# A change to a kernel

A Trainium2 kernel in raw Bass. Each change is traced through the code before it is run; then its result is given, and at the end why.

## The inputs

From the reference program:

~~~python
D_MODEL = 1024
BATCH = 1
SEQ = 256
DEPTH = 2
CHUNK = 64
N_MIXERS = 2
MLSTM_HEADS = 4
MLSTM_DK = 128
MLSTM_DV = 256
CONV_W = 4
POOL_WINDOWS = (2, 4, 8, 16)
POOL_GROUPS = 4
POOL_GW = D_MODEL // POOL_GROUPS
MEM_LEN = 256
XATTN_HEADS = 4
XATTN_HD = D_MODEL // XATTN_HEADS
D_FF = 4 * D_MODEL
N_A = (DEPTH + 1) // 2
N_B = DEPTH // 2
ALPHA = (2 * DEPTH) ** 0.25
BETA = (8 * DEPTH) ** -0.25
LN_EPS = 1e-5
DEPTH_2 = 1
N_DIFF_HEADS = 4
DIFF_HEAD_DIM = 64
DIFF_WIDTH = N_DIFF_HEADS * 2 * DIFF_HEAD_DIM
N_MLA_HEADS = 4
MLA_NOPE_DIM = 128
MLA_ROPE_DIM = 64
MLA_QK_DIM = MLA_NOPE_DIM + MLA_ROPE_DIM
MLA_V_DIM = 128
MLA_Q_RANK = 384
MLA_KV_RANK = 256
MLA_WIDTH = N_MLA_HEADS * MLA_V_DIM
MIX_WIDTH = DIFF_WIDTH + MLA_WIDTH
IN_WIDTH = 3 * DIFF_WIDTH + MLA_Q_RANK + MLA_KV_RANK + MLA_ROPE_DIM
IN_SPLITS = [DIFF_WIDTH, 2 * DIFF_WIDTH, 3 * DIFF_WIDTH,
             3 * DIFF_WIDTH + MLA_Q_RANK, 3 * DIFF_WIDTH + MLA_Q_RANK + MLA_KV_RANK]
N_MOD = 6
EPS = 1e-6
def setup_inputs(seed=0):
    out = dict(first_inputs(seed))
    for name, value in second_inputs(seed + 1).items():
        if name != "x":
            out[name + "_2"] = value
    return out
def setup_inputs(seed=0):
    import zlib
    import numpy as np
    out = dict(_drawn_inputs(seed))
    spreads = {}
    factors = {'mlstm_norm_g': 8.0,
     'pool_scale': 8.0,
     'mlp_b1': 6.071,
     'mlp_b2': 3.276,
     'lambda_q1_2': 3.104,
     'g_q_lat_2': 4.933}
    for name, (base, spread) in spreads.items():
        noise = np.random.default_rng([zlib.crc32(name.encode()), seed]).standard_normal(out[name].shape)
        drawn = base * np.exp(spread * noise) if base else spread * noise
        out[name] = __import__('jax').numpy.asarray(drawn.astype(out[name].dtype))
    for name, factor in factors.items():
        out[name] = (out[name] * factor).astype(out[name].dtype)
    return out
~~~

## The kernel

This version passes the check below. Parts that the changes do not touch are left out, as marked.

~~~python
import math
from contextlib import ExitStack
import numpy as np
import concourse.bass as bass
from concourse import mybir
F32 = mybir.dt.float32
F32R = mybir.dt.float32r
ACT = mybir.ActivationFunctionType
ALU = mybir.AluOpType
AX = mybir.AxisListType.X
ALPHA = 4 ** 0.25
LN_EPS = 1e-5
EPS = 1e-6
NEG = -1e30
NR = 4
NS = 4
CH = 2048
# ... lines 18 to 20 left out
C_LNG, C_LNB, C_B1, C_NG, C_C = 32, 80, 128, 192, 200
# ... lines 22 to 24 left out
    def __init__(self, sem):
        self.sem, self.at, self.n = sem, {}, 0
    def add(self, key):
        self.n += 1
        assert self.at.setdefault(key, self.n) == self.n, key
        return self.sem
    def __getitem__(self, key):
        assert key in self.at or not Count.known, key
        return self.sem, self.at.get(key, 1)
class Steps:
    def __init__(self, sem):
        self.sem, self.n = sem, 0
    def add(self):
        self.n += 1
        return self.sem
    def now(self):
        return self.sem, self.n
class Dry:
    def then_inc(self, sem, by=1):
        return self
# ... lines 45 to 48 left out
    def rows(w, k0, nk, c0, c1):
        return w[k0 * 128:(k0 + nk) * 128, c0:c1].rearrange("(k p) c -> p k c", p=128)
    def add(name, src, a, b):
        out.append((name, src, a, b))
# ... lines 53 to 107 left out
def on_dve(t, q):
    return q % 2 == 1 and (t == 1 or q == 1)
# ... lines 110 to 112 left out
    part = lambda a: o[:, :, a:a + 128].rearrange("p k (h c) -> p k h c", h=2)
# ... lines 114 to 117 left out
def build_program(nc, I, out):
    ctx = ExitStack()
    with ctx:
        def sb(name, shape, dt=F32):
            return ctx.enter_context(nc.sbuf_tensor(name, shape, dt))
        def sem(name):
            return ctx.enter_context(nc.semaphore(name))
        counts = []
        def count(name):
            counts.append(Count(sem(name)))
            return counts[-1]
        RAW = [sb(f"raw{i}", [128, CH]) for i in range(NR)]
        WH = [sb(f"wh{i}", [128, CH], F32R) for i in range(NS)]
        WL = [sb(f"wl{i}", [128, CH], F32R) for i in range(NS)]
        X = sb("X", [128, 2, 1024])
        U = sb("U", [128, 2, 1024])
        S = sb("S", [128, 8, 256])
        XH = sb("XH", [128, 8, 256], F32R)
        XL = sb("XL", [128, 8, 256], F32R)
        KV = sb("KV", [128, 4096])
        AR = sb("AR", [128, 8800])
        FHT = sb("FHT", [128, 1280], F32R)
        FLT = sb("FLT", [128, 1280], F32R)
        FH = [FHT[:, 512 * i:512 * i + 512] for i in range(2)]
        FL = [FLT[:, 512 * i:512 * i + 512] for i in range(2)]
        BV = [sb(f"bv{i}", [128, 1024]) for i in range(2)]
        IDN = sb("IDN", [128, 128])
        PC = sb("PC", [128, 278])
        SM = sb("SM", [128, 352])
        BN = sb("BN", [128, 2, 16])
        YB = [ctx.enter_context(nc.psum_tensor(f"YB{i}", [128, 512], F32)) for i in range(4)]
        WB = [ctx.enter_context(nc.psum_tensor(f"WB{i}", [128, 512], F32)) for i in range(4)]
        sm_at = {}
        def cols(key, n):
            if key not in sm_at:
                a = max((b for _, b in sm_at.values()), default=0)
                sm_at[key] = (a, a + n)
                assert a + n <= 352
            a, b = sm_at[key]
            return SM[:, a:b]
# ... lines 158 to 186 left out
        MOD = AR[:, 0:6144]
# ... lines 188 to 212 left out
        TR = BV[1][:, 256:384].rearrange("p (n t c) -> p n t c", n=2, t=2)
        LB = BV[1][:, 640:896].rearrange("p (n c) -> p n c", n=4)
        LAM = cols("lam", 4)
        JX = {"mix": [KV[:, 2048:3072], KV[:, 3072:4096]]}
# ... lines 217 to 222 left out
        M = {chunks[n][0]: m for m, n in enumerate(mms)}
        s_raw = [sem(f"raw_in{i}") for i in range(NR)]
        landed = lambda n: (s_raw[n % NR], 16 * (n // NR + 1))
        ends, freed, bank_of, bv_of = {}, {}, {}, {}
        d_idn, d_rows, d_gates, d_tab, d_mem, d_mod, d_wm, d_tb, d_lam, d_out0, d_out1 = (
            sem("in_" + n) for n in "idn rows gates tab mem mod wm tb lam out0 out1".split())
        d_x = [sem(f"in_x{t}") for t in range(2)]
        d_bv = [sem(f"in_bv{n}") for n in range(2)]
        w_hi, w_lo, w_ada, w_pool = (count(n) for n in "w_hi w_lo w_ada w_pool".split())
        pe_turn, pe_front, pe_mlstm, pe_rows, pe_xa, pe_mlp, pe_pool, pe_mod, pe_mix, pe_ffn = (
            count("pe_" + n) for n in "turn front mlstm rows xa mlp pool mod mix ffn".split())
        act_front, act_mlstm, act_y, act_ln, act_xa, act_mlp, act_pool, act_mod, act_mix, act_ffn = (
# ... lines 235 to 242 stand in the diff
            def bank(key):
                i = used[0] % 4
                used[0] += 1
                if holder[i] is not None:
                    e.wait_ge(*freed.get(holder[i], (dve_own, 1)))
# ... lines 248 to 285 left out
            def rows(stage, j, names, xs, first, last, free=None, amid=None):
                ms = [M[n] for n in names]
                for t in range(2):
# ... lines 289 to 291 left out
                    for i, (nb, n) in enumerate(order):
# ... lines 293 to 300 left out
                        if last and n == len(ms) - 1:
                            f.then_inc(pe_rows.add((stage, t, nb)))
                if not last:
                    f.then_inc(pe_rows.add((stage, j)))
                for m in ms:
# ... lines 306 to 321 stand in the diff
                for f in range(2):
# ... lines 323 to 325 left out
                p.then_inc(cnt.add(key))
            def turn(key, src, ks, cnt):
                W = bank(key)
                for n, k in enumerate(ks):
                    f = e.transpose(W[:, 128 * n:128 * n + 128], src(k), IDN[:, :])
                f.then_inc(cnt.add(key))
# ... lines 332 to 397 left out
            def keys(j):
                m, W = M["mk", j], bank(("mk", j))
                for f in range(2):
                    p = fm(m, 8, 256, 128 * f, W[:, 256 * f:256 * f + 256],
                           hi=mt_hi if j == f == 0 else None, lo=mt_lo if j == f == 0 else None)
                p.then_inc(pe_mlstm.add(("mk", j)))
                ends[m] = pe_mlstm["mk", j]
# ... lines 405 to 415 left out
            def head_c(h):
# ... lines 417 to 419 left out
                for t in range(2):
                    Y = YB[(2 * h + t) % 4]
# ... lines 422 to 425 left out
                    else:
# ... lines 427 to 435 stand in the diff
            head_a(2)
            head_c(1)
            keys(3)
# ... lines 439 to 444 left out
            def y(j):
                return ((YH, YL, 2 * j) if j < 2 else (XH, XL, 2 * j)) + (
                    lambda t, k: e.wait_ge(*act_y["y", t, j // 2]), lambda t, k: e.wait_ge(*dve_y["y", t, j // 2]))
# ... lines 448 to 450 left out
            panel("mv", 1, pe_mlstm)
# ... lines 452 to 474 stand in the diff
                    for f in range(2):
# ... lines 476 to 490 left out
                def turned(h):
# ... lines 492 to 508 left out
                def x(h):
                    return (XH, XL, 2 * h, lambda t, k: e.wait_ge(*act_xa["o", i, h]),
                            lambda t, k: e.wait_ge(*dve_xa["o", i, h]))
                def free(t, nb):
                    return act_xa["ct", i, nb] if t == 0 else dve_ln["u", s, t, nb]
                s_ = f"wo{i}"
# ... lines 515 to 527 left out
                turned(2)
                rows(s_, 0, [("wo", i, 0)], [x(0)], True, False, free)
                values(2)
# ... lines 531 to 537 stand in the diff
                            lambda t, k: e.wait_ge(*dve_mlp["h", i, j]))
                def free(t, nb):
                    return act_mlp["ct", i, nb] if t == 0 else dve_ln["u", s, t, nb]
# ... lines 541 to 563 left out
            ws = [bank(("pool", n)) for n in range(4)]
# ... lines 565 to 572 stand in the diff
                                     start=True, stop=True)
# ... lines 574 to 580 left out
                for g in range(4):
# ... lines 582 to 594 stand in the diff
                    c = 24 * n + k
                    p = e.matmul(o[:, 2 * k:2 * k + 2], MOD[:, 128 * c:128 * c + 128], ONE[:, 0:2], start=True, stop=True)
                p.then_inc(pe_mod.add(("mc", n)))
            def late():
                e.wait_ge(*w_ada[N["ada", 7, 2]])
                e.wait_ge(*dve_mod["one"])
                modulation(0, bank("mod"))
            mlp(1, "11", late)
# ... lines 603 to 609 stand in the diff
                             ).then_inc(pe_mod.add(("g", n, h)))
            e.wait_ge(*act_mod["g", 0, 0])
            modulation(1, YB[0])
            def latent(name, width, Y, t, free, amid=None):
                e.wait_ge(*free)
                for kh in range(2):
                    m = M[name, kh]
                    new = name == "kl"
                    p = tm(m, 4, width, 0, width, Y[:, 0:width], t, 4 * kh, kh == 0, kh == 1,
                           hi=ln_hi("mix", t, 4 * kh) if new else None, lo=ln_lo("mix", t, 4 * kh) if new else None,
                           amid=amid if kh == 1 else None)
# ... lines 621 to 738 left out
            def xo(b):
                if b < 2:
                    hi = lambda t, k: e.wait_ge(*act_mix["xd", b])
                    lo = lambda t, k: e.wait_ge(*dve_mix["xd", b])
                else:
                    hi = lambda t, k: e.wait_ge(*act_mix["mo", 2 * b - 4 + k])
                    lo = lambda t, k: e.wait_ge(*dve_mix["mo", 2 * b - 4 + k])
                return XH, XL, 2 * b, hi, lo
            def mixed(n):
# ... lines 748 to 755 stand in the diff
                     "c": diff_v, "d": diff_o, "e": mla_s, "f": mla_t, "g": mla_v, "r": mixed}
# ... lines 757 to 763 stand in the diff
                    p = fm(m, 8, 256, 128 * f, W[:, 256 * f:256 * f + 256])
                p.then_inc(pe_ffn.add((name, j)))
                ends[m] = pe_ffn[name, j]
            def down(js):
                def free(t, nb):
                    return dve_mix["gated", 1, nb] if t else dve_ffn["u", 0] if nb else act_ffn["g", 0]
# ... lines 770 to 784 left out
        def scalar(e):
# ... lines 786 to 867 left out
            def keys(j):
                hi_to(M["mk", j] + 3)
                W = bank_of.get(("mk", j), WB[0])
                e.wait_ge(*pe_mlstm["mk", j])
                e.copy(KT[:, 2 * j:2 * j + 2, :], halves(W[:, :])).then_inc(act_mlstm.add(("mk", j)))
                freed["mk", j] = act_mlstm["mk", j]
# ... lines 874 to 922 left out
            def norm(s, g, b, between):
                for t in range(2):
                    tk = slice(128 * t, 128 * t + 128)
                    for q in range(4):
# ... lines 927 to 933 left out
                        f.then_inc(act_ln.add(("s", s, t, q)))
                        freed["ln", s, t, q] = act_ln["s", s, t, q]
                        e.wait_ge(*act_ln["s", s, t, q])
                        e.copy(XH[:, 2 * q:2 * q + 2, tk], S[:, 2 * q:2 * q + 2, tk]
                               ).then_inc(act_ln.add(("hi", s, t, q)))
# ... lines 939 to 947 stand in the diff
                    e.wait_ge(*{"wq": pe_xa, "w1": pe_mlp}[name[0]][("pair",) + name])
                    e.copy(CT[n], YB[n][:, :]).then_inc(cnt.add(("ct", i, n)))
            def xattn(i):
# ... lines 951 to 968 left out
                def turned(h):
                    W = bank_of.get(("xt", i, h), WB[0])
                    e.wait_ge(*pe_xa["t", i, h])
                    if h > 0:
                        e.wait_ge(*pe_xa["v", i, h - 1])
                    e.copy(PT, W[:, :]).then_inc(act_xa.add(("pt", i, h)))
                    freed["xt", i, h] = act_xa["pt", i, h]
                def values(h):
                    W = bank_of.get(("xv", i, h), WB[0])
                    e.wait_ge(*pe_xa["v", i, h])
                    e.copy(XH[:, 2 * h:2 * h + 2, :], halves(W[:, :])).then_inc(act_xa.add(("o", i, h)))
                pair_out([("wq", i, 0), ("wq", i, 1)], act_xa, i)
                q(0)
# ... lines 982 to 991 stand in the diff
# ... lines 992 to 1000 left out
            def mlp(i, R0):
                pair_out([("w1", i, 0), ("w1", i, 1)], act_mlp, i)
# ... lines 1003 to 1012 stand in the diff
                                         bias=PC[:, c:c + 1])
                    p.then_inc(act_mlp.add(("r", i, j)))
# ... lines 1015 to 1023 stand in the diff
            ln(0, 1, M["wo", 0, 3] + 3)
            mlp(0, TMP)
# ... lines 1026 to 1035 left out
            ln(1, 1, M["wo", 1, 3] + 3)
# ... lines 1037 to 1050 stand in the diff
                hi_to(M["w2", 1, 15] + 4)
# ... lines 1052 to 1058 left out
            def latent(name, t, dst, n):
                W, w = YB[{"kl": 2, "ql": 0}[name] + t], cols((name, t), 2)
                e.wait_ge(*pe_mix[name, t])
                e.copy(dst, W[:, 0:dst.shape[1]])
                if name == "ql":
                    e.wait_ge(*act_mix["kl", t])
                e.activation(V2[:, t, 0:n], W[:, 0:n], ACT.Square, accum_out=w[:, 0:1]).then_inc(act_mix.add((name, t)))
# ... lines 1066 to 1225 left out
        def vector(e):
            at, steps_ = [0, 0], Steps(dve_own)
            def step(f):
                f.then_inc(steps_.add())
                e.wait_ge(*steps_.now())
# ... lines 1231 to 1409 left out
            def evac(s, t, q, g, b):
                tk = slice(128 * t, 128 * t + 128)
                W = bank_of.get(("ln", s, t, q), WB[0])
                e.wait_ge(*pe_turn["ln", s, t, q])
                for n, k in enumerate((2 * q, 2 * q + 1)):
                    p = e.tensor_scalar(S[:, k, tk], W[:, 128 * n:128 * n + 128], g(k), b(k), ALU.mult, ALU.add)
                p.then_inc(dve_ln.add(("s", s, t, q)))
# ... lines 1417 to 1491 stand in the diff
                def scores(h):
                    W, w = bank_of.get(("xs", i, h), WB[0]), cols(("xs", i, h), 6)
# ... lines 1494 to 1520 left out
                lo_to(M["wo", i, 1] + 3)
# ... lines 1522 to 1550 stand in the diff
                tk = slice(128 * t, 128 * t + 128)
                for g in range(4):
                    W = bank_of.get(("pool", g), WB[0])
                    e.wait_ge(*act_pool[t, g])
# ... lines 1555 to 1575 stand in the diff
            def modulation_out(n, o):
                a, g = 16 * n, (C_GM, C_GF)[n]
                e.wait_ge(*pe_mod["mc", n])
                e.tensor_copy(MC[:, a:a + 16], o[:, 0:32].rearrange("p (n a) -> p n a", a=2)[:, :, 0]
                              ).then_inc(dve_mod.add(("mcc", n)))
                e.wait_ge(*dve_mod["mcc", n])
                e.scalar_tensor_tensor(MC[:, a + 8:a + 16], MC[:, a + 8:a + 16], 1.0, PC[:, g:g + 8],
                                       ALU.add, ALU.mult).then_inc(dve_mod.add(("mc", n)))
            def late():
# ... lines 1585 to 1620 stand in the diff
                e.tensor_reduce(LAM[:, 0:2], LB[:, 0:2, :], AX, ALU.add).then_inc(dve_mix.add("lam1"))
# ... lines 1622 to 1624 left out
            def latent(name, t, dst, n):
                w = cols((name, t), 2)
                e.wait_ge(*po_mix[name, t])
                e.tensor_scalar(dst[:, 0:n], dst[:, 0:n], w[:, 1:2], None, ALU.mult).then_inc(dve_mix.add((name, t)))
# ... lines 1629 to 1639 left out
            def rotary(_):
                cs, sn = TR[:, 0], TR[:, 1]
# ... lines 1642 to 1747 left out
            def gated(rows, cnt, n, t, h):
                cs = slice(512 * h, 512 * h + 512)
                e.wait_ge(*pe_rows[rows, t, h])
# ... lines 1751 to 1757 stand in the diff
                n = j % 2
# ... lines 1759 to 1781 left out
            gi, g_in = bv_of.get("final", (0, (d_bv[0], 16)))
            for t in range(2):
                for h in range(2):
                    gated("down", dve_ffn, 1, t, h)
                e.wait_ge(*po_ln["r", "out", t])
# ... lines 1787 to 1793 stand in the diff
            def step(f):
                f.then_inc(steps_.add())
                e.wait_ge(*steps_.now())
            def bvec(name, src):
# ... lines 1798 to 1804 left out
            def rsqrt(o, x, sem_):
                e.tensor_tensor(o, x, MH[:, 0:o.shape[1]], ALU.pow).then_inc(sem_)
# ... lines 1807 to 1820 left out
            def ln_stats(s, ts=(0, 1)):
                for t in ts:
                    e.wait_ge(*dve_ln["var", s, t])
                    rsqrt(BN[:, t, 14:15], BN[:, t, 13:14], po_ln.add(("r", s, t)))
            def layer_norm(i, j):
                s = f"{i}{j}"
# ... lines 1827 to 1857 stand in the diff
            p = N["pool",]
# ... lines 1859 to 1864 left out
            users[n] = w_pool["scaled"]
# ... lines 1866 to 1872 stand in the diff
            bvec(("g", "12"), I["ln_g"][1, 2])
            bvec(("b", "12"), I["ln_b"][1, 2])
# ... lines 1875 to 1898 left out
        def sync(e):
# ... lines 1900 to 1927 left out
                e.dma_start(dst, src).then_inc(d_rows, 16)
# ... lines 1929 to 1935 stand in the diff
                    for k, x in enumerate(("q1", "q2", "k1", "k2")):
# ... lines 1937 to 2000 left out
~~~

## The check

Each version is built for the chip and then run in the instruction-level simulator with its race detector on. The run must end, and the outputs must be finite and agree with the reference within bounds. A version can fail by a data race, a semaphore race, a deadlock, NaN or inf, wrong values, a read of memory that it has not written, or a refusal by the build. The simulator fills memory that was never written with NaN and refuses most reads of bytes that still belong to an earlier tile.

## Change 1, to the kernel above

~~~diff
--- before.py
+++ after.py
@@ -235,8 +235,8 @@
             count("act_" + n) for n in "front mlstm y ln xa mlp pool mod mix ffn".split())
         dve_zero, dve_front, dve_mlstm, dve_y, dve_ln, dve_xa, dve_mlp, dve_pool, dve_mod, dve_mix, dve_ffn = (
             count("dve_" + n) for n in "zero front mlstm y ln xa mlp pool mod mix ffn".split())
-        po_front, po_mlstm, po_ln, po_x, po_mod, po_mix = (
-            count("po_" + n) for n in "front mlstm ln x mod mix".split())
+        po_front, po_mlstm, po_ln, po_mod, po_mix = (
+            count("po_" + n) for n in "front mlstm ln mod mix".split())
         act_own, dve_own, po_own = (sem(n + "_own") for n in ("act", "dve", "po"))
         def tensor(e):
             used, holder = [0], [None] * 4
@@ -306,16 +306,34 @@
                     ends[m] = pe_rows[(stage, 1, 1) if last else (stage, j)]
             def pair(s, names, cnt, free):
                 ms = [M[n] for n in names]
-                for t in range(2):
-                    for n, m in enumerate(ms):
-                        if t == 0:
-                            e.wait_ge(*free(n))
-                        f = tm(m, 8, 256, 0, 256, YB[n][:, 256 * t:256 * t + 256], t, 0, True, True,
-                               hi=ln_hi(s, t) if n == 0 else None, lo=ln_lo(s, t) if n == 0 else None,
-                               amid=(lambda: ln_turn(s, 1)) if t == 0 and n == 1 else None)
-                        if t == 1:
-                            f.then_inc(cnt.add(("pair",) + names[n]))
-                            ends[m] = cnt[("pair",) + names[n]]
+                def part(n, t, w, x, ks, wait=None, start=False, stop=False):
+                    for k in ks:
+                        if wait:
+                            wait(k)
+                        f = e.matmul(YB[n][:, 256 * t:256 * t + 256], x[:, k, 128 * t:128 * t + 128],
+                                     w[ms[n] % NS][:, 256 * k:256 * k + 256], start=start and k == 0,
+                                     stop=stop and k == 7)
+                    return f
+                def first(n, t):
+                    hi = ln_hi(s, t) if n == 0 else None
+                    e.wait_ge(*w_hi[ms[n]])
+                    part(n, t, WH, XH, range(4), hi, start=True)
+                    e.wait_ge(*w_lo[ms[n]])
+                    part(n, t, WL, XH, range(4))
+                    part(n, t, WH, XH, range(4, 8), hi)
+                    part(n, t, WL, XH, range(4, 8))
+                for n in range(2):
+                    e.wait_ge(*free(n))
+                    first(n, 0)
+                part(0, 0, WH, XL, range(8), ln_lo(s, 0), stop=True)
+                ln_turn(s, 1, 0)
+                part(1, 0, WH, XL, range(8), stop=True)
+                ln_turn(s, 1, 1)
+                for n in range(2):
+                    first(n, 1)
+                    key = ("pair",) + names[n]
+                    part(n, 1, WH, XL, range(8), ln_lo(s, 1) if n == 0 else None, stop=True).then_inc(cnt.add(key))
+                    ends[ms[n]] = cnt[key]
             def turn_pair(key, src, ready, cnt):
                 W = bank(key)
                 e.wait_ge(*ready)
@@ -427,9 +445,9 @@
                         e.matmul(Y[:, 0:258], C[:, 128:256], V1[:, 0, h, :], start=True, stop=False)
                         p = e.matmul(Y[:, 0:258], C[:, 256:384], V1[:, 1, h, :], start=False, stop=True)
                     p.then_inc(pe_mlstm.add(("c", h, t)))
-            keys(0)
             head_a(0)
             head_a(1)
+            keys(0)
             keys(1)
             head_c(0)
             keys(2)
@@ -452,23 +470,33 @@
             rows("wout", 0, [("wout", 0)], [y(0)], True, False, lambda t, nb: dve_y["u", 2 + t, nb])
             y_turn(1)
             rows("wout", 1, [("wout", 1)], [y(1)], False, False)
-            def ln_turn(s, t):
-                for q in range(4):
-                    if q % 2 == 0:
-                        e.wait_ge(*dve_ln["z", s, t, q // 2])
-                    turn(("ln", s, t, q), lambda k: U[:, t, 128 * k:128 * k + 128], (2 * q, 2 * q + 1), pe_turn)
+            def by_row(s):
+                return s not in ("mix", "ffn")
+            def ln_turn(s, t, h):
+                if by_row(s):
+                    e.wait_ge(*dve_ln["x", s, t, h])
+                    turn(("ln", s, t, h), lambda k: X[:, t, 128 * k:128 * k + 128], range(4 * h, 4 * h + 4), pe_turn)
+                else:
+                    e.wait_ge(*dve_ln["z", s, t, h])
+                    for q in (2 * h, 2 * h + 1):
+                        turn(("ln", s, t, q), lambda k: U[:, t, 128 * k:128 * k + 128], (2 * q, 2 * q + 1), pe_turn)
             def ln_hi(s, t, k0=0):
                 def wait(k):
-                    if (k0 + k) % 2 == 0:
-                        q = (k0 + k) // 2
-                        e.wait_ge(*(dve_ln if on_dve(t, q) else act_ln)["hi", s, t, q])
+                    k = k0 + k
+                    if by_row(s):
+                        if k % 4 == 0:
+                            e.wait_ge(*act_ln["hi", s, t, k // 4])
+                    elif k % 2 == 0:
+                        e.wait_ge(*(dve_ln if on_dve(t, k // 2) else act_ln)["hi", s, t, k // 2])
                 return wait
             def ln_lo(s, t, k0=0):
+                n = 4 if by_row(s) else 2
                 def wait(k):
-                    if (k0 + k) % 2 == 0:
-                        e.wait_ge(*dve_ln["lo", s, t, (k0 + k) // 2])
+                    if (k0 + k) % n == 0:
+                        e.wait_ge(*dve_ln["lo", s, t, (k0 + k) // n])
                 return wait
-            rows("wout", 2, [("wout", 2), ("wout", 3)], [y(2), y(3)], False, True, amid=lambda: ln_turn("00", 0))
+            rows("wout", 2, [("wout", 2), ("wout", 3)], [y(2), y(3)], False, True, amid=lambda: ln_turn("00", 0, 0))
+            ln_turn("00", 0, 1)
             def xattn(i, s, after):
                 def q(h):
                     m, W = M["wq", i, h], bank(("xq", i, h))
@@ -531,7 +559,8 @@
                 turned(3)
                 rows(s_, 1, [("wo", i, 1)], [x(1)], False, False)
                 values(3)
-                rows(s_, 2, [("wo", i, 2), ("wo", i, 3)], [x(2), x(3)], False, True, amid=lambda: ln_turn(after, 0))
+                rows(s_, 2, [("wo", i, 2), ("wo", i, 3)], [x(2), x(3)], False, True, amid=lambda: ln_turn(after, 0, 0))
+                ln_turn(after, 0, 1)
             def mlp(i, s, late=None):
                 def x(j):
                     return (halves(FH[j % 2]), halves(FL[j % 2]), 0, lambda t, k: e.wait_ge(*act_mlp["h", i, j]),
@@ -565,8 +594,9 @@
             e.wait_ge(d_wm, 16)
             m = M["pool",]
             for t in range(2):
-                e.wait_ge(*dve_ln["x", "02", t])
                 for k in range(8):
+                    if k % 4 == 0:
+                        e.wait_ge(*dve_ln["x", "02", t, k // 4])
                     o = ws[k // 2][:, 256 * (k % 2):256 * (k % 2) + 256]
                     if t == 0:
                         p = e.matmul(o[:, 0:128], X[:, 0, 128 * k:128 * k + 128], wm(k // 2, 0, 128),
@@ -582,13 +612,14 @@
                     if g % 2 == 0:
                         e.wait_ge(*dve_ln["u", "02", t, g // 2])
                     if t == 1 and g == 3:
-                        ln_turn("10", 0)
+                        ln_turn("10", 0, 0)
                     p = tm(m, 2, 256, 512 * g, 512 * g + 256, YB[2 * t + g // 2][:, 256 * (g % 2):256 * (g % 2) + 256],
                            t, 2 * g, True, True, hi=lambda k: e.wait_ge(*act_pool[t, g]),
                            lo=lambda k: e.wait_ge(*dve_pool[t, g]))
                     if g % 2:
                         p.then_inc(pe_rows.add(("pool", t, g // 2)))
             ends[m] = pe_rows["pool", 1, 1]
+            ln_turn("10", 0, 1)
             xattn(1, "10", "11")
             def modulation(n, o):
                 for k in range(16):
@@ -603,7 +634,8 @@
             for n in range(2):
                 for h in range(2):
                     if n == h == 1:
-                        ln_turn("mix", 0)
+                        ln_turn("mix", 0, 0)
+                        ln_turn("mix", 0, 1)
                     e.wait_ge(*dve_ln["u", "12", n, h])
                     src = (2048, 5120)[n] + 512 * h
                     e.matmul(YB[2 * n + h][:, :], ONE, MOD[:, src:src + 512], start=True, stop=True
@@ -748,8 +780,11 @@
                 j = (0, 2, 1, 3)[n]
                 rows("wout2", n, [("wout2", j)], [xo(j)], n == 0, False,
                      (lambda t, nb: (act_mix["dv", nb] if t == 0 else act_mix["kl", nb])) if n == 0 else None)
+            def turn_mix():
+                ln_turn("mix", 1, 0)
+                ln_turn("mix", 1, 1)
             latent("kl", 320, YB[2], 0, act_mod["g", 1, 0])
-            latent("ql", 384, YB[0], 0, dve_mod["mc", 1], lambda: ln_turn("mix", 1))
+            latent("ql", 384, YB[0], 0, dve_mod["mc", 1], turn_mix)
             latent("kl", 320, YB[3], 1, act_mod["g", 1, 1])
             latent("ql", 384, YB[1], 1, act_mod["g", 0, 1])
             steps = {"k": dqk, "l": latents, "z": rope_key, "v": dv, "u": kv_up, "q": q_up, "a": diff_s, "b": diff_t,
@@ -757,7 +792,8 @@
             for f, n in MIXER:
                 if f in steps:
                     steps[f](int(n))
-            rows("wout2", 4, [("wout2", 1), ("wout2", 3)], [xo(1), xo(3)], False, True, amid=lambda: ln_turn("ffn", 0))
+            rows("wout2", 4, [("wout2", 1), ("wout2", 3)], [xo(1), xo(3)], False, True, amid=lambda: ln_turn("ffn", 0, 0))
+            ln_turn("ffn", 0, 1)
             def up(name, j):
                 m, W = M[name, j], bank((name, j))
                 for f in range(2):
@@ -939,9 +975,15 @@
                     if t == 0:
                         between()
             def ln(i, j, m):
-                c = C_LNG + (i * 3 + j) * 8
-                norm(f"{i}{j}", lambda k: PC[:, c + k:c + k + 1], lambda k: PC[:, c + 48 + k:c + 49 + k],
-                     lambda: hi_to(m))
+                s = f"{i}{j}"
+                for t in range(2):
+                    for h in range(2):
+                        W = bank_of.get(("ln", s, t, h), WB[0])
+                        e.wait_ge(*pe_turn["ln", s, t, h])
+                        e.copy(XH[:, 4 * h:4 * h + 4, 128 * t:128 * t + 128],
+                               W[:, :].rearrange("p (k c) -> p k c", k=4)).then_inc(act_ln.add(("hi", s, t, h)))
+                    if t == 0:
+                        hi_to(m)
             def pair_out(names, cnt, i):
                 for n, name in enumerate(names):
                     hi_to(M[name] + 3)
@@ -982,10 +1024,11 @@
                 hi_to(M["wq", i, 2] + 3)
                 q(1)
                 q(2)
+                hi_to(M["wq", i, 3] + 3)
                 scores(0)
                 q(3)
+                turned(0)
                 scores(1)
-                turned(0)
                 scores(2)
                 values(0)
                 turned(1)
@@ -1003,10 +1046,9 @@
                 for j in range(16):
                     if j > 0:
                         hi_to(M["w1", i, max(j, 2)] + 3)
-                    W, R = bank_of.get(("w1", i, j), WB[0]), R0[:, 512 * (j % 2):512 * (j % 2) + 512]
+                    W, R = bank_of.get(("w1", i, j), WB[0]), R0[:, 0:512]
+                    RS = R0[:, 512 + 512 * (j % 2):1024 + 512 * (j % 2)]
                     e.wait_ge(*pe_mlp["w1", i, j])
-                    if j > 1:
-                        e.wait_ge(*dve_mlp["h", i, j - 2])
                     for f in range(2):
                         c = C_B1 + 32 * i + 2 * j + f
                         p = e.activation(R[:, 256 * f:256 * f + 256], W[:, 256 * f:256 * f + 256], ACT.Relu,
@@ -1015,9 +1057,13 @@
                     freed["w1", i, j] = act_mlp["r", i, j]
                     e.wait_ge(*act_mlp["r", i, j])
                     if j > 1:
+                        e.wait_ge(*dve_mlp["h", i, j - 2])
+                    e.activation(RS, R, ACT.Square).then_inc(act_mlp.add(("s", i, j)))
+                    if j > 1:
                         hi_to(M["w2", i, j - 2] + 3)
                         e.wait_ge(*ends.get(M["w2", i, j - 2], (act_own, 1)))
-                    e.activation(FH[j % 2], R, ACT.Square).then_inc(act_mlp.add(("h", i, j)))
+                    e.wait_ge(*act_mlp["s", i, j])
+                    e.copy(FH[j % 2], RS).then_inc(act_mlp.add(("h", i, j)))
                 hi_to(M["w2", i, 14] + 3)
             ln(0, 0, M["wout", 3] + 3)
             xattn(0)
@@ -1037,14 +1083,14 @@
             mlp(1, KV)
             def rms_half(s, t, h):
                 cs = slice(512 * h, 512 * h + 512)
-                e.activation(JX[s][t][:, cs], X[:, t, cs], ACT.Square, scale=1 / 32, accum_out=BN[:, t, 12 + h:13 + h]
+                e.activation(JX[s][t][:, cs], X[:, t, cs], ACT.Square, scale=1 / 32, accum_out=cols(("rms", s, t), 4)[:, h:h + 1]
                              ).then_inc(act_ln.add(("ms", s, t, h)))
             def gate_rows(n, h):
                 e.wait_ge(*pe_mod["g", n, h])
                 e.copy(GB[:, n, 512 * h:512 * h + 512], YB[2 * n + h][:, :]).then_inc(act_mod.add(("g", n, h)))
             def mix_half(t):
-                e.wait_ge(*dve_ln["x", "12", t])
                 for h in range(2):
+                    e.wait_ge(*dve_ln["x", "12", t, h])
                     rms_half("mix", t, h)
             def mix_between():
                 gate_rows(1, 1)
@@ -1417,75 +1463,89 @@
                 freed["ln", s, t, q] = dve_ln["s", s, t, q]
                 e.wait_ge(*dve_ln["s", s, t, q])
                 e.tensor_copy(XH[:, 2 * q:2 * q + 2, tk], S[:, 2 * q:2 * q + 2, tk]).then_inc(dve_ln.add(("hi", s, t, q)))
-            def low(s, t, q):
+            def rms_low(s, t, q):
                 tk = slice(128 * t, 128 * t + 128)
                 e.wait_ge(*(dve_ln if on_dve(t, q) else act_ln)["hi", s, t, q])
                 e.tensor_tensor(XL[:, 2 * q:2 * q + 2, tk], S[:, 2 * q:2 * q + 2, tk],
                                 XH[:, 2 * q:2 * q + 2, tk].bitcast(F32), ALU.subtract
                                 ).then_inc(dve_ln.add(("lo", s, t, q)))
-            def turn_norm(s, stage, z, g, b, before_z=None, between=None):
+            def rms_turn(s, stage, z, g, b):
                 stage(0, 0)
                 stage(0, 1)
-                if before_z:
-                    before_z()
                 z(0, 0)
                 z(0, 1)
                 stage(1, 0)
                 evac(s, 0, 1, g, b)
-                low(s, 0, 0)
-                low(s, 0, 1)
+                rms_low(s, 0, 0)
+                rms_low(s, 0, 1)
                 stage(1, 1)
-                low(s, 0, 2)
-                low(s, 0, 3)
-                if between:
-                    between()
+                rms_low(s, 0, 2)
+                rms_low(s, 0, 3)
                 z(1, 0)
                 z(1, 1)
                 evac(s, 1, 1, g, b)
                 evac(s, 1, 3, g, b)
                 for q in range(4):
-                    low(s, 1, q)
-            def ln_head(s, rows, t, h, x_in, alpha):
-                cs = slice(512 * h, 512 * h + 512)
-                if h == 0:
-                    e.wait_ge(*x_in(t))
-                e.wait_ge(*pe_rows[rows, t, h])
-                e.scalar_tensor_tensor(U[:, t, cs], X[:, t, cs], alpha, YB[2 * t + h][:, :], ALU.mult, ALU.add
-                                       ).then_inc(dve_ln.add(("u", s, t, h)))
-                e.wait_ge(*dve_ln["u", s, t, h])
-                e.bn_stats(BN[:, t, 6 * h:6 * h + 6], U[:, t, cs]).then_inc(steps_.add())
-                if h == 1:
-                    e.wait_ge(*steps_.now())
-                    step(e.bn_aggr(BN[:, t, 12:14], BN[:, t, 0:12]))
-                    e.tensor_scalar(BN[:, t, 13:14], BN[:, t, 13:14], LN_EPS, None, ALU.add
-                                    ).then_inc(dve_ln.add(("var", s, t)))
-            def layer_norm(i, j, rows, x_in, alpha=ALPHA, before_z=None, between=None):
-                s = f"{i}{j}"
-                c = C_LNG + (i * 3 + j) * 8
-                def z(t, h):
-                    cs = slice(512 * h, 512 * h + 512)
+                    rms_low(s, 1, q)
+            class Norm:
+                def __init__(self, i, j, rows, x_in):
+                    self.s, self.rows, self.x_in = f"{i}{j}", rows, x_in
+                    self.g, self.g_in = bv_of.get(("g", self.s), (0, (d_bv[0], 16)))
+                    self.b, self.b_in = bv_of.get(("b", self.s), (1, (d_bv[1], 16)))
+                def head(self, t, h):
+                    s, cs = self.s, slice(512 * h, 512 * h + 512)
+                    e.wait_ge(*self.x_in(t, h))
+                    e.wait_ge(*pe_rows[self.rows, t, h])
+                    e.scalar_tensor_tensor(U[:, t, cs], X[:, t, cs], ALPHA, YB[2 * t + h][:, :], ALU.mult, ALU.add
+                                           ).then_inc(dve_ln.add(("u", s, t, h)))
+                    e.wait_ge(*dve_ln["u", s, t, h])
+                    e.bn_stats(BN[:, t, 6 * h:6 * h + 6], U[:, t, cs]).then_inc(steps_.add())
+                    if h == 1:
+                        e.wait_ge(*steps_.now())
+                        step(e.bn_aggr(BN[:, t, 12:14], BN[:, t, 0:12]))
+                        e.tensor_scalar(BN[:, t, 13:14], BN[:, t, 13:14], LN_EPS, None, ALU.add
+                                        ).then_inc(dve_ln.add(("var", s, t)))
+                def centre(self, t, h):
+                    s, cs = self.s, slice(512 * h, 512 * h + 512)
+                    e.wait_ge(*self.g_in)
+                    e.scalar_tensor_tensor(U[:, t, cs], U[:, t, cs], BN[:, t, 12:13], BV[self.g][:, cs],
+                                           ALU.subtract, ALU.mult).then_inc(dve_ln.add(("c", s, t, h)))
+                def scale(self, t, h):
+                    s, cs = self.s, slice(512 * h, 512 * h + 512)
+                    e.wait_ge(*self.b_in)
                     e.wait_ge(*po_ln["r", s, t])
-                    e.tensor_scalar(U[:, t, cs], U[:, t, cs], BN[:, t, 12:13], BN[:, t, 14:15], ALU.subtract, ALU.mult
-                                    ).then_inc(dve_ln.add(("z", s, t, h)))
-                turn_norm(s, lambda t, h: ln_head(s, rows, t, h, x_in, alpha), z,
-                          lambda k: PC[:, c + k:c + k + 1], lambda k: PC[:, c + 48 + k:c + 49 + k], before_z, between)
-            def layer_norm_rows(i, rows, x_in):
-                s = f"{i}2"
-                gi, g_in = bv_of.get(("g", s), (0, (d_bv[0], 16)))
-                bi, b_in = bv_of.get(("b", s), (1, (d_bv[1], 16)))
-                def centre(t):
-                    e.wait_ge(*po_ln["r", s, t])
-                    e.wait_ge(*g_in)
-                    step(e.scalar_tensor_tensor(U[:, t, :], U[:, t, :], BN[:, t, 12:13], BV[gi][:, :],
-                                                ALU.subtract, ALU.mult))
-                def scale(t):
-                    e.wait_ge(*b_in)
+                    e.wait_ge(*dve_ln["c", s, t, h])
+                    e.scalar_tensor_tensor(X[:, t, cs], U[:, t, cs], BN[:, t, 14:15], BV[self.b][:, cs],
+                                           ALU.mult, ALU.add).then_inc(dve_ln.add(("x", s, t, h)))
+                def low(self, t, h):
+                    s = self.s
+                    W, at_ = bank_of.get(("ln", s, t, h), WB[0]), (slice(None), slice(4 * h, 4 * h + 4),
+                                                                  slice(128 * t, 128 * t + 128))
+                    e.wait_ge(*act_ln["hi", s, t, h])
+                    e.tensor_tensor(XL[at_], W[:, :].rearrange("p (k c) -> p k c", k=4), XH[at_].bitcast(F32),
+                                    ALU.subtract).then_inc(dve_ln.add(("lo", s, t, h)))
+                    freed["ln", s, t, h] = dve_ln["lo", s, t, h]
+                def first(self):
                     for h in range(2):
-                        cs = slice(512 * h, 512 * h + 512)
-                        p = e.scalar_tensor_tensor(X[:, t, cs], U[:, t, cs], BN[:, t, 14:15], BV[bi][:, cs],
-                                                   ALU.mult, ALU.add)
-                    p.then_inc(dve_ln.add(("x", s, t)))
-                return lambda t, h: ln_head(s, rows, t, h, x_in, 1.0), centre, scale
+                        self.centre(0, h)
+                        self.scale(0, h)
+                def second(self):
+                    self.head(1, 0)
+                    self.head(1, 1)
+                    self.centre(1, 0)
+                    self.low(0, 0)
+                    self.scale(1, 0)
+                    self.low(0, 1)
+                    self.centre(1, 1)
+                    self.scale(1, 1)
+                    self.low(1, 0)
+                    self.low(1, 1)
+            def layer_norm(i, j, rows, x_in):
+                n = Norm(i, j, rows, x_in)
+                n.head(0, 0)
+                n.head(0, 1)
+                n.first()
+                n.second()
             def xattn(i):
                 def q(h):
                     lo_to(M["wq", i, h] + 3)
@@ -1522,29 +1582,31 @@
                 values(3)
                 lo_to(M["wo", i, 2] + 3)
             def mlp(i, R0, late=None):
-                RS = R0[:, 1024:1536]
                 for n in range(2):
                     lo_to(M["w1", i, n] + 3)
                 for j in range(16):
                     if j > 0:
                         lo_to(M["w1", i, max(j, 2)] + 3)
-                    R = R0[:, 512 * (j % 2):512 * (j % 2) + 512]
-                    e.wait_ge(*act_mlp["r", i, j])
-                    if j > 0:
-                        e.wait_ge(*dve_mlp["h", i, j - 1])
-                    step(e.tensor_tensor(RS, R, R, ALU.mult))
                     if j > 1:
                         lo_to(M["w2", i, j - 2] + 3)
+                    RS = R0[:, 512 + 512 * (j % 2):1024 + 512 * (j % 2)]
                     e.wait_ge(*act_mlp["h", i, j])
                     e.tensor_tensor(FL[j % 2], RS, FH[j % 2].bitcast(F32), ALU.subtract
                                     ).then_inc(dve_mlp.add(("h", i, j)))
+                    if 4 <= j < 8:
+                        n, b_in = bv_of.get(("b2", i), (0, (d_bv[0], 16)))
+                        t, h = divmod(j - 4, 2)
+                        cs = slice(512 * h, 512 * h + 512)
+                        e.wait_ge(*b_in)
+                        e.scalar_tensor_tensor(X[:, t, cs], BV[n][:, cs], 1 / ALPHA, X[:, t, cs], ALU.mult, ALU.add
+                                               ).then_inc(dve_mlp.add(("b2", i, t, h)))
                 if late:
                     late()
                 lo_to(M["w2", i, 14] + 3)
-            layer_norm(0, 0, "wout", lambda t: (d_x[t], 16))
+            layer_norm(0, 0, "wout", lambda t, h: (d_x[t], 16))
             lo_to(M["wout", 3] + 3)
             xattn(0)
-            layer_norm(0, 1, "wo0", lambda t: po_x["00", t])
+            layer_norm(0, 1, "wo0", lambda t, h: dve_ln["x", "00", t, h])
             lo_to(M["wo", 0, 3] + 3)
             mlp(0, TMP)
             def pool_lows(t):
@@ -1555,21 +1617,26 @@
                     e.tensor_tensor(XL[:, 2 * g:2 * g + 2, tk], halves(W[:, :])[:, :, tk],
                                     XH[:, 2 * g:2 * g + 2, tk].bitcast(F32), ALU.subtract).then_inc(dve_pool.add((t, g)))
                     freed["pool", g] = dve_pool[t, g]
-            head, centre, scale = layer_norm_rows(0, "w20", lambda t: po_x["mlp0", t])
-            head(0, 0)
-            head(0, 1)
-            centre(0)
-            scale(0)
-            head(1, 0)
-            head(1, 1)
+            n02 = Norm(0, 2, "w20", lambda t, h: dve_mlp["b2", 0, t, h])
+            n02.head(0, 0)
+            n02.head(0, 1)
+            n02.first()
+            n02.head(1, 0)
+            n02.head(1, 1)
             pool_lows(0)
-            centre(1)
-            scale(1)
-            layer_norm(1, 0, "pool", lambda t: dve_ln["x", "02", t], before_z=lambda: pool_lows(1),
-                       between=lambda: lo_to(M["pool",] + 2))
+            for h in range(2):
+                n02.centre(1, h)
+                n02.scale(1, h)
+            n10 = Norm(1, 0, "pool", lambda t, h: dve_ln["x", "02", t, h])
+            n10.head(0, 0)
+            pool_lows(1)
+            n10.head(0, 1)
+            n10.first()
+            lo_to(M["pool",] + 2)
+            n10.second()
             lo_to(M["pool",] + 3)
             xattn(1)
-            layer_norm(1, 1, "wo1", lambda t: po_x["10", t])
+            layer_norm(1, 1, "wo1", lambda t, h: dve_ln["x", "10", t, h])
             lo_to(M["wo", 1, 3] + 3)
             e.wait_ge(*pe_xa["v", 1, 3])
             e.memset(ONE, 1.0).then_inc(dve_mod.add("one"))
@@ -1585,36 +1652,37 @@
                 modulation_out(0, bank_of.get("mod", WB[0]))
                 freed["mod"] = dve_mod["mcc", 0]
             mlp(1, KV, late)
-            head, centre, scale = layer_norm_rows(1, "w21", lambda t: po_x["mlp1", t])
+            n12 = Norm(1, 2, "w21", lambda t, h: dve_mlp["b2", 1, t, h])
             def rms_z(s, t, h):
                 cs = slice(512 * h, 512 * h + 512)
                 e.wait_ge(*po_ln["r", s, t])
-                e.tensor_scalar(U[:, t, cs], X[:, t, cs], BN[:, t, 14:15], None, ALU.mult
+                e.tensor_scalar(U[:, t, cs], X[:, t, cs], cols(("rms", s, t), 4)[:, 3:4], None, ALU.mult
                                 ).then_inc(dve_ln.add(("z", s, t, h)))
             g, b = lambda k: MC[:, 8 + k:9 + k], lambda k: MC[:, k:k + 1]
-            head(0, 0)
-            head(0, 1)
-            centre(0)
-            scale(0)
-            head(1, 0)
-            head(1, 1)
+            n12.head(0, 0)
+            n12.head(0, 1)
+            n12.first()
+            n12.head(1, 0)
+            n12.head(1, 1)
             rms_z("mix", 0, 0)
             rms_z("mix", 0, 1)
-            centre(1)
+            n12.centre(1, 0)
+            n12.scale(1, 0)
             evac("mix", 0, 1, g, b)
-            low("mix", 0, 0)
-            low("mix", 0, 1)
-            scale(1)
+            rms_low("mix", 0, 0)
+            rms_low("mix", 0, 1)
+            n12.centre(1, 1)
+            n12.scale(1, 1)
             modulation_out(1, YB[0])
-            low("mix", 0, 2)
-            low("mix", 0, 3)
+            rms_low("mix", 0, 2)
+            rms_low("mix", 0, 3)
             lo_to(M["w2", 1, 15] + 4)
             rms_z("mix", 1, 0)
             rms_z("mix", 1, 1)
             evac("mix", 1, 1, g, b)
             evac("mix", 1, 3, g, b)
             for q in range(4):
-                low("mix", 1, q)
+                rms_low("mix", 1, q)
             def minus_lambda(_):
                 e.wait_ge(d_lam, 64)
                 step(e.tensor_tensor(LB[:, 0:2, :], LB[:, 0:2, :], LB[:, 2:4, :], ALU.mult))
@@ -1751,7 +1819,7 @@
                 step(e.tensor_tensor(U[:, t, cs], YB[2 * t + h][:, :], GB[:, n, cs], ALU.mult))
                 e.tensor_tensor(X[:, t, cs], X[:, t, cs], U[:, t, cs], ALU.add).then_inc(cnt.add(("gated", t, h)))
             lo_to(M["wout2", 1] + 3)
-            turn_norm("ffn", lambda t, h: gated("wout2", dve_mix, 0, t, h), lambda t, h: rms_z("ffn", t, h),
+            rms_turn("ffn", lambda t, h: gated("wout2", dve_mix, 0, t, h), lambda t, h: rms_z("ffn", t, h),
                       lambda k: MC[:, 24 + k:25 + k], lambda k: MC[:, 16 + k:17 + k])
             lo_to(M["wout2", 3] + 3)
             def product(j, W):
@@ -1787,7 +1855,7 @@
                 e.wait_ge(*g_in)
                 for h in range(2):
                     cs = slice(512 * h, 512 * h + 512)
-                    e.scalar_tensor_tensor(U[:, t, cs], X[:, t, cs], BN[:, t, 14:15], BV[gi][:, cs],
+                    e.scalar_tensor_tensor(U[:, t, cs], X[:, t, cs], cols(("rms", "out", t), 4)[:, 3:4], BV[gi][:, cs],
                                            ALU.mult, ALU.mult).then_inc(dve_ffn.add(("out", t, h)))
         def gpsimd(e):
             steps_, loads, users = Steps(po_own), [0], [None, None]
@@ -1827,31 +1895,21 @@
                 gi, g_in = bvec(("g", s), I["ln_g"][i, j])
                 bi, b_in = bvec(("b", s), I["ln_b"][i, j])
                 ln_stats(s)
-                e.wait_ge(*dve_ln["lo", s, 1, 3])
-                for t in range(2):
-                    e.wait_ge(*g_in)
-                    step(e.tensor_tensor(X[:, t, :], U[:, t, :], BV[gi][:, :], ALU.mult))
-                    e.wait_ge(*b_in)
-                    e.tensor_tensor(X[:, t, :], X[:, t, :], BV[bi][:, :], ALU.add).then_inc(po_x.add((s, t)))
-                users[:] = [po_x[s, 1]] * 2
+                users[:] = [dve_ln["x", s, 1, 1]] * 2
             def before_mlp(i):
-                n, b_in = bvec(("b2", i), I["mlp_b2"][i])
-                e.wait_ge(*po_x[f"{i}1", 1])
-                for t in range(2):
-                    step(e.tensor_scalar(X[:, t, :], X[:, t, :], ALPHA, None, ALU.mult))
-                    e.wait_ge(*b_in)
-                    e.tensor_tensor(X[:, t, :], X[:, t, :], BV[n][:, :], ALU.add).then_inc(po_x.add((f"mlp{i}", t)))
-                users[n] = po_x[f"mlp{i}", 1]
+                n, _ = bvec(("b2", i), I["mlp_b2"][i])
+                users[n] = dve_mlp["b2", i, 1, 1]
             def rms_stats(s, ts=(0, 1)):
                 for t in ts:
                     e.wait_ge(*act_ln["ms", s, t, 1])
-                    step(e.tensor_scalar(BN[:, t, 13:14], BN[:, t, 13:14], BN[:, t, 12:13], EPS, ALU.add, ALU.add))
-                    rsqrt(BN[:, t, 14:15], BN[:, t, 13:14], po_ln.add(("r", s, t)))
+                    w = cols(("rms", s, t), 4)
+                    step(e.tensor_scalar(w[:, 2:3], w[:, 1:2], w[:, 0:1], EPS, ALU.add, ALU.add))
+                    rsqrt(w[:, 3:4], w[:, 2:3], po_ln.add(("r", s, t)))
             e.wait_ge(*pe_mlstm["c", 3, 1])
+            step(e.memset(MOD, 0.0))
+            e.dma_start(MOD[0:1, :], I["b_ada_2"][0].rearrange("(a c) -> a c", a=1)).then_inc(d_mod, 16)
             layer_norm(0, 0)
             layer_norm(0, 1)
-            step(e.memset(MOD, 0.0))
-            e.dma_start(MOD[0:1, :], I["b_ada_2"][0].rearrange("(a c) -> a c", a=1)).then_inc(d_mod, 16)
             e.dma_start(WM, I["c_win"]).then_inc(d_wm, 16)
             before_mlp(0)
             n, s_in = bvec("scale", I["pool_scale"][0])
@@ -1866,7 +1924,7 @@
             bvec(("g", "02"), I["ln_g"][0, 2])
             bvec(("b", "02"), I["ln_b"][0, 2])
             ln_stats("02")
-            users[:] = [dve_ln["x", "02", 1]] * 2
+            users[:] = [dve_ln["x", "02", 1, 1]] * 2
             layer_norm(1, 0)
             layer_norm(1, 1)
             before_mlp(1)
@@ -1929,7 +1987,7 @@
             for n in range(2, len(chunks)):
                 if n == N["kl", 0] + 8:
                     e.wait_ge(*pe_mod["mc", 1])
-                    e.wait_ge(*dve_ln["x", "12", 1])
+                    e.wait_ge(*dve_ln["x", "12", 1, 1])
                     for dst, src in ((BV[0][:, :], I["c_alibi"]), (BV[1][:, 0:256], I["c_causal"]),
                                      (BV[1][:, 256:384], I["c_rope_t"]), (AR[:, 8192:8704], I["c_rope_f"])):
                         e.dma_start(dst, src).then_inc(d_tb, 16)
~~~

### Trace

1. Hunks in order.
 - Semaphore `po_x` is dropped.
 - `pair` is rewritten: YB0/YB1, XH/XL, WH/WL.
 - PE's `keys(0)` moves behind `head_a(1)`.
 - `ln_turn` takes a half `h` and, for every norm except "mix"/"ffn", transposes X, four chunks per bank.
 - The amid calls and pool waits go by halves.
 - ACT `ln` copies PSUM straight to XH.
 - `xattn` on ACT is reordered.
 - ACT `mlp` uses one R and two RS, with a new key "s".
 - rms statistics move from BN to `cols(("rms", s, t), 4)`.
 - DVE gets the class `Norm`, writes X itself, and adds b2 at j = 4..7.
 - GpSimd loses its X work, and its MOD memset moves earlier.
 - The sync wait gets an index.

2. `pair` values. For n=0, t=0: WH·XH over k 0..3 with start at k=0, WL·XH 0..3, WH·XH 4..7, WL·XH 4..7, then WH·XL 0..7 with stop at k=7. That is all three products, each once. n=0 and n=1 accumulate interleaved, but in YB[0] and YB[1]. `first(n, 1)` starts in columns 256:512 of the same bank; the Trainium skill's PSUM page says `first_mm` clears bits of the whole bank, not data, and columns 0:256 already hold their finished sum. Nothing is lost.

3. Can `pair` deadlock with DVE? `part(0, 0, WH, XL, ..)` waits for `lo s 0 0` and `lo s 0 1`. In `second`, the items before them are the heads (1,0) and (1,1), centre(1,0) and scale(1,0). The heads need `pe_rows` of t=1, issued before `pair`; scale needs `po_ln r s 1`, which follows `var`. Then `ln_turn(s,1,0)` waits for x(1,0), already issued. `first(1,0)` also needs `w_lo[ms[1]]`: for "10" `lo_to(M["pool",] + 2)` stands before `n10.second()`; for "01"/"11" `lo_to(M["wo", i, 2] + 3)` is wo3+2, the second w1 panel. For "00" the earlier `lo_to` is not printed.

4. Banks. (0,0), (0,1), (1,0), (1,1) take four of four WB banks. The next `bank` waits for ("ln", s, 0, 0), freed by `dve_ln lo`, which DVE issues without needing that next bank. ACT reads W after `pe_turn`, and DVE's `low` reads it after `act_ln hi`, so the two never read one bank together.

5. Does the hi copy overwrite XH while rows still read it? The last wo stage reads chunks 4..7; the amid turn (0,0) lets ACT write only chunks 0..3 of tokens 0:128. Turn (0,1), chunks 4..7, is issued after `rows`, and matmuls complete in program order according to the TensorE page. In pool at t=1, g=3, the outstanding read is tokens 128:256, while the write goes to tokens 0:128. Disjoint.

6. `Norm` arithmetic: U = (U − mean)·g, X = U·rstd + b. This equals the layer norm with its affine part. centre reads BN 12 after `step(bn_aggr)`; scale waits for `dve_ln["c", ...]` and `r`. Next layer's head waits for x(t, h), or for b2 (t, h), which DVE issues after it, before it rewrites U or BN; x(t,1) comes after c(t,1) on one counter, so BN[12:15] is free by the next aggregate.

7. Does `n10.first` overwrite X[:, 0] while PE's pooling for t=1 may still read it? `pool_lows(1)` precedes it on DVE and waits `act_pool[1, g]` for all g, which follow the PE window products. Closed. x "02" 1 0 also comes after `pool_lows(0)`, so PE's second-tile writes into the ws banks do not meet DVE reads.

8. b2. j=4..7 give (t,h) = (0,0), (0,1), (1,0), (1,1). X + b2/ALPHA, then head's ALPHA·X + Y, gives ALPHA·x + b2 + Y. PE's transposes of X precede `pair` or stand in it, and `pair` precedes w1 4, whose `act_mlp h 4` DVE has awaited. Head waits `b2 i t h`. The BV slot: loads g00 0, b00 1, g01 0, b01 1, b2 0, scale 1, g02 0; g02 waits `dve_mlp b2 0 1 1`. For i=1 b2 is load 12, slot 0, and b12, load 14, waits for it.

9. ACT `mlp`. Relu j rewrites R, read by Square j−1: `e.wait_ge(*act_mlp["s", i, j])` in trip j−1 closes it. RS[j%2] at columns 512 or 1024 is rewritten after `dve_mlp h j−2`, which follows both the FH copy and DVE's subtraction. FH[j%2] waits `ends` of w2 j−2. FL[j%2] is ordered through `act_mlp h j`. At j=15 the same slots recur. Extent stays 1536 columns.

10. rms. `rms_half("mix", 0, 0)` may now start at x(0,0) while centre(0,1) still reads BN[:, 0, 12]; the new `cols` bytes remove that collision. All printed readers (`rms_stats`, `rms_z`, the final product) use columns 0..3 consistently. Growth is 3·2·4 = 24 of 352 columns; the total cannot be formed, since most `cols` calls are left out.

11. xattn on ACT: can `turned(0)` before `scores(1)` block? It waits for PE's transpose of head 0, which depends on head-0 softmax, already done by `scores(0)`. Counting banks q0 0, q2 1, q1 2, s0 3, q3 0, s1 1, t0 2, the transpose needs only q1's bank freed. `hi_to(wq 3 + 3)` needs the end of wq 2, which ACT's `q(2)` has already awaited. No cycle in these lines.

12. `keys(0)` on PE: head_a takes banks first. ACT's order there is not printed; a cycle would need PE, up to the end of its `keys(0)`, to wait for something that comes only behind ACT's own `keys(0)`. Undecided, with no printed evidence for one.

13. The MOD memset now runs right after the wait for `pe_mlstm c 3 1`. MOD is AR[:, 0:6144]. xattn(1) already ran after MOD was filled, so xattn's shared buffers lie elsewhere. mlp(0)'s TMP was not ordered against the old memset, so it too is separate. Whether the mLSTM output stage still reads AR there is in left-out lines; the PE products that read V1 have ended by that wait.

14. Removed waits. GpSimd's wait on `lo s 1 3` protected U and X, which it no longer touches. `users` now names the last DVE reader of both BV slots, x(s,1,1).

15. Forecast: no printed line yields a fault. The riskiest new access is the early MOD memset, closed as far as printed by `e.wait_ge(*pe_mlstm["c", 3, 1])`; next is `n10.first` on X[:, 0], closed by `pool_lows(1)`. The remaining doubt is AR's layout and the SM column total. A pass is the likelier result.

Verdict before the run: it passes the check (chance of passing: 73 in 100).

### Result

The version passed the check.

## Why change 1 passed

A near version failed with a data race:

~~~text
RaceCondition: Single-core race (core 0)
WRITE(BN) without proper synchronization with prior op READ(BN) which is DVE instruction #475, but this WRITE is only synchronized with DVE instructions through #474.
Prior Instruction I-2970 : DVE TensorScalarPtr wait:S[in_bv1]>=112 out=[dt.float32@U_set+512:[[2048, 128], [1, 512]]] in=[dt.float32@U_set+512:[[2048, 128], [1, 512]], dt.float32@BN_set+12:[[32, 128], [1, 1]], dt.float32@bv1_set+512:[[1024, 128], [1, 512]]] op0=AluOpType.subtract reverse0=False op1=AluOpType.mult reverse1=False apply_transpose=False is_tensor_scalar_addr=False is_scalar_tensor_tensor=True is_tensor_tensor_scan=False negate_second_output=False  update:S[dve_ln]++1
[cut]
~~~

From that version to this one:

~~~diff
--- before.py
+++ after.py
@@ -1084,5 +1084,5 @@
             def rms_half(s, t, h):
                 cs = slice(512 * h, 512 * h + 512)
-                e.activation(JX[s][t][:, cs], X[:, t, cs], ACT.Square, scale=1 / 32, accum_out=BN[:, t, 12 + h:13 + h]
+                e.activation(JX[s][t][:, cs], X[:, t, cs], ACT.Square, scale=1 / 32, accum_out=cols(("rms", s, t), 4)[:, h:h + 1]
                              ).then_inc(act_ln.add(("ms", s, t, h)))
             def gate_rows(n, h):
@@ -1657,5 +1657,5 @@
                 cs = slice(512 * h, 512 * h + 512)
                 e.wait_ge(*po_ln["r", s, t])
-                e.tensor_scalar(U[:, t, cs], X[:, t, cs], BN[:, t, 14:15], None, ALU.mult
+                e.tensor_scalar(U[:, t, cs], X[:, t, cs], cols(("rms", s, t), 4)[:, 3:4], None, ALU.mult
                                 ).then_inc(dve_ln.add(("z", s, t, h)))
             g, b = lambda k: MC[:, 8 + k:9 + k], lambda k: MC[:, k:k + 1]
@@ -1856,5 +1856,5 @@
                 for h in range(2):
                     cs = slice(512 * h, 512 * h + 512)
-                    e.scalar_tensor_tensor(U[:, t, cs], X[:, t, cs], BN[:, t, 14:15], BV[gi][:, cs],
+                    e.scalar_tensor_tensor(U[:, t, cs], X[:, t, cs], cols(("rms", "out", t), 4)[:, 3:4], BV[gi][:, cs],
                                            ALU.mult, ALU.mult).then_inc(dve_ffn.add(("out", t, h)))
         def gpsimd(e):
@@ -1903,6 +1903,7 @@
                 for t in ts:
                     e.wait_ge(*act_ln["ms", s, t, 1])
-                    step(e.tensor_scalar(BN[:, t, 13:14], BN[:, t, 13:14], BN[:, t, 12:13], EPS, ALU.add, ALU.add))
-                    rsqrt(BN[:, t, 14:15], BN[:, t, 13:14], po_ln.add(("r", s, t)))
+                    w = cols(("rms", s, t), 4)
+                    step(e.tensor_scalar(w[:, 2:3], w[:, 1:2], w[:, 0:1], EPS, ALU.add, ALU.add))
+                    rsqrt(w[:, 3:4], w[:, 2:3], po_ln.add(("r", s, t)))
             e.wait_ge(*pe_mlstm["c", 3, 1])
             step(e.memset(MOD, 0.0))
~~~

The change splits the last layer norm by halves, so `mix_half` now waits on `e.wait_ge(*dve_ln["x", "12", t, h])` and ACT may square half 0 before half 1 is normalised. In `first`, the order is centre(0,0), scale(0,0), centre(0,1), scale(0,1), and each `centre` reads the mean `BN[:, t, 12:13]`.

The near version kept `accum_out=BN[:, t, 12 + h:13 + h]`. For h=0 that write lands on the mean, and the wait for x(0,0) says nothing about centre(0,1). The message fits: the read is at `BN_set+12`, with `U_set+512` and `bv1_set+512`, which is centre(0,1), and the write is ordered only through DVE #474, likely scale(0,0). The writer is cut from the message; it is likely `rms_half("mix", 0, 0)`.

Here `cols(("rms", s, t), 4)[:, h:h + 1]` gives the sums their own SM columns, and `rms_stats`, `rms_z` and the final product follow them. The deciding rule, from the message, is that a write must be synchronised with the earlier read of those bytes. The old kernel was safe because `e.wait_ge(*dve_ln["x", "12", t])` was raised only by the second half's scale, after its single centring over all columns. Harm on a chip from the near version: not run.

The trace in hindsight. The forecast was right. Step 10 decided it: it named x(0,0), centre(0,1) and `BN[:, 0, 12]`, the same read that the near version's message prints, though step 15 ranked the MOD memset and `n10.first` above it. Steps 3, 11, 12 and 13 rested partly on left-out lines: panel order, the bank count in cross-attention, ACT's order around `keys(0)`, and where V1 and the mLSTM buffers lie in AR. The pass settles for the simulator that `keys(0)` does not deadlock, that the early MOD memset does not race, and that the SM total stays within 352.

To carry over. When a wait on a whole row is split into halves, list every scratch column that the early consumer writes and check whether the other half's producer still reads it, as `BN[:, t, 12:13]` was here.
